# A change to a kernel

A Trainium2 kernel in Tile for eight cores. Each change is traced through the code before it is run; then its result is given, and at the end why.

## The inputs

From the reference program:

~~~python
D_MODEL = 1024
BATCH = 1
SEQ = 2048
DEPTH = 2
N_MIXERS = 2
N_A = (DEPTH + 1) // 2
N_B = DEPTH // 2
WIDTH = 3 * D_MODEL // 2
LRU_HEADS = 12
LRU_BLOCK = WIDTH // LRU_HEADS
CONV_A = 4
CONV_B = 3
LRU_C = 8.0
NORM_EPS = 1e-6
kernel_name = "hybrid_rglru_shortconv_trunk"
_drawn_inputs = setup_float32
def setup_float32(seed: int = 0) -> dict:
    key = jax.random.key(0)
    ks = jax.random.split(key, 16)
    f32 = jnp.float32
    x = jax.random.normal(ks[0], (BATCH, SEQ, D_MODEL), f32)
    norm_g = 1.0 + 0.02 * jax.random.normal(ks[1], (DEPTH, D_MODEL), f32)
    a_w_in = jax.random.normal(ks[2], (N_A, D_MODEL, 2 * WIDTH), f32) * D_MODEL ** -0.5
    a_conv_w = jax.random.normal(ks[3], (N_A, CONV_A, WIDTH), f32) * CONV_A ** -0.5
    a_conv_b = 0.02 * jax.random.normal(ks[4], (N_A, WIDTH), f32)
    a_gate_w = jax.random.normal(ks[5], (N_A, LRU_HEADS, LRU_BLOCK, 2 * LRU_BLOCK), f32) * LRU_BLOCK ** -0.5
    a_gate_b = 0.02 * jax.random.normal(ks[6], (N_A, LRU_HEADS, 2 * LRU_BLOCK), f32)
    a0 = jax.random.uniform(ks[7], (N_A, WIDTH), f32, minval=0.9, maxval=0.999)
    a_lambda = jnp.log(a0) - jnp.log1p(-a0)
    a_w_out = jax.random.normal(ks[8], (N_A, WIDTH, D_MODEL), f32) * WIDTH ** -0.5
    b_w_in = jax.random.normal(ks[9], (N_B, D_MODEL, 4 * WIDTH), f32) * D_MODEL ** -0.5
    b_conv_w = jax.random.normal(ks[10], (N_B, CONV_B, WIDTH), f32) * CONV_B ** -0.5
    b_w_out = jax.random.normal(ks[11], (N_B, WIDTH, D_MODEL), f32) * WIDTH ** -0.5
    final_g = 1.0 + 0.02 * jax.random.normal(ks[12], (D_MODEL,), f32)
    return {"x": x, "norm_g": norm_g, "a_w_in": a_w_in, "a_conv_w": a_conv_w,
            "a_conv_b": a_conv_b, "a_gate_w": a_gate_w, "a_gate_b": a_gate_b,
            "a_lambda": a_lambda, "a_w_out": a_w_out, "b_w_in": b_w_in,
            "b_conv_w": b_conv_w, "b_w_out": b_w_out, "final_g": final_g}
def setup_float32(seed=0):
    import zlib
    import numpy as np
    out = dict(_drawn_inputs(seed))
    spreads = {}
    factors = {'a_gate_b': 8.0, 'final_g': 2.887}
    for name, (base, spread) in spreads.items():
        noise = np.random.default_rng([zlib.crc32(name.encode()), seed]).standard_normal(out[name].shape)
        drawn = base * np.exp(spread * noise) if base else spread * noise
        out[name] = __import__('jax').numpy.asarray(drawn.astype(out[name].dtype))
    for name, factor in factors.items():
        out[name] = (out[name] * factor).astype(out[name].dtype)
    return out
def setup_inputs():
    return {k: jnp.asarray(v).astype(jnp.bfloat16) for k, v in setup_float32(0).items()}
~~~

## The kernel

This version passes the check below. Lines that stand in the diff are not repeated here, as marked.

~~~python
import concourse.bass as bass
import concourse.tile as tile
from concourse import mybir
from concourse.libnrt import (
    PhysicalAddress,
    get_dma_mask_from_physical,
    logical_to_physical_core_id,
)
F32 = mybir.dt.float32
BF = mybir.dt.bfloat16
ALU = mybir.AluOpType
AF = mybir.ActivationFunctionType
ENG = mybir.EngineType
GROUPS = [list(range(8))]
D = 1024
W = 1536
KD = 8
H = 12
P = 128
EPS = 1e-6
NP = 3
def input_shard_spec():
    return {}
def kernel(tc, ins, outs):
    nc = tc.nc
    V, S, G, T, SP = nc.vector, nc.scalar, nc.gpsimd, nc.tensor, nc.sync
    pid = nc.partition_id()
    x = ins["x"][0]
    w_in_a = ins["a_w_in"][0].rearrange("(k p) c -> p k c", p=P)
    w_out_a = ins["a_w_out"][0].rearrange("(k p) c -> p k c", p=P)
    w_in_b = ins["b_w_in"][0].rearrange("(k p) c -> p k c", p=P)
    w_out_b = ins["b_w_out"][0].rearrange("(k p) c -> p k c", p=P)
# ... lines 33 to 39 stand in the diff
        tc.manual_schedule(engines={ENG.PE, ENG.Activation, ENG.SP, ENG.DVE}),
    ):
        def bank(dtype=F32):
            return pp.tile([P, 512 if dtype == F32 else 1024], dtype, name="ps", tag="ps")
        ident = cp.tile([P, P], BF, name="ident")
        G.memset(ident[:], 0.0)
        G.affine_select(
            out=ident[:], in_=ident[:], compare_op=ALU.not_equal, fill=1.0, base=0,
            pattern=[[-1, P]], channel_multiplier=1,
        )
        nhalf = cp.tile([P, 1], F32, name="nhalf")
        V.memset(nhalf[:], -0.5)
# ... lines 52 to 82 stand in the diff
            if t0 is None:
                V.tensor_scalar(ms[:n], ss1, 1.0 / D, EPS, ALU.mult, ALU.add)
            else:
# ... lines 86 to 163 stand in the diff
            c0 = (h % 3) * P
            for k in range(KD):
# ... lines 166 to 179 stand in the diff
            for t in range(2):
# ... lines 181 to 196 stand in the diff
        af = [ap.tile([P, 6, 2], F32, name=f"af{g}") for g in range(2)]
        def emit_aend(g):
            h0, n = 6 * g, 6
            lg = tp.tile([P, 6, 2], F32, name="lg", tag="lg")
            V.scalar_tensor_tensor(
                lg[:], rsum[:, h0 : h0 + n, :], 128.0, spm4[:, h0 : h0 + n].unsqueeze(2).broadcast_to([P, n, 2]), ALU.add, ALU.mult
            )
            S.activation(csend[g][:, 0], lg[:], AF.Exp)
# ... lines 205 to 221 stand in the diff
                inc = cc.remote_dma_broadcast_einops(
                    crecv[g][:], csend[g][:].rearrange("p a h s -> p (a h s)"), remote_sem=rs, repeat="R p f -> S p R f"
                )
                cc.wait_inc(rs, inc, acquire=[crecv[g][:]])
        seq = [ap.tile([P, 2, 6, 17], F32, name=f"seq{g}") for g in range(2)]
        pre = [ap.tile([P, 6, 17], F32, name=f"pre{g}") for g in range(2)]
        for g in range(2):
            V.memset(seq[g][:], 0.0)
        def carry(g):
            h0, n = 6 * g, 6
            rv = crecv[g][:].rearrange("p r (a h s) -> p a h s r", a=2, h=n)
            for q in range(2):
                V.tensor_copy(seq[g][:, q, :, 1:17].rearrange("p h (s r) -> p h s r", s=2), rv[:, q])
            V.tensor_tensor_scan(
                pre[g][:].rearrange("p h c -> p (h c)"), seq[g][:, 0].rearrange("p h c -> p (h c)"),
                seq[g][:, 1].rearrange("p h c -> p (h c)"), 0.0, ALU.mult, ALU.add,
            )
            hin = tp.tile([P, n, 2], F32, name="hin", tag="hin")
            for s in range(2):
# ... lines 241 to 252 stand in the diff
            if 0 <= i - 1 < H:
# ... lines 254 to 270 stand in the diff
            for t in range(2):
                h = 2 * j + t
                for k in range(KD):
                    T.matmul(
                        ps[:, t * 256 : (t + 1) * 256], w_g[h // 3][:, k, (h % 3) * P : (h % 3 + 1) * P],
# ... lines 276 to 299 stand in the diff
            T.matmul(
                ps[:], y, wt[h // 3][:, h % 3, nn * 512 : (nn + 1) * 512],
                start=h == 0, stop=h == H - 1,
            )
        for h in range(6):
            for s in range(2):
                for nn in range(2):
                    mm_out(pso[s][nn], ya[:, h, s * P : (s + 1) * P], w_oa, h, nn)
        for s in range(2):
# ... lines 309 to 336 stand in the diff
        yb = [ap.tile([P, H, P], BF, name=f"yb{s}", tag=f"t{4+s}") for s in range(2)]
        V.memset(vrecv[0][:, 0, :], 0.0)
        def proj(ps, off, which, c, s):
# ... lines 340 to 346 stand in the diff
            for t in range(2):
# ... lines 348 to 355 stand in the diff
            )
        def halo(s):
            G.tensor_copy(vsend[s][:], vt[s][:, :, 128:130])
            with tc.collective(replica_groups=GROUPS, shared_outs=[vrecv[s][:, 1:9, :]], sems=1) as cc:
                (rs,) = cc.sems
                inc = cc.remote_dma_broadcast_einops(
                    vrecv[s][:, 1:9, :], vsend[s][:].rearrange("p h c -> p (h c)"), remote_sem=rs, repeat="R p f -> S p R f"
                )
                cc.wait_inc(rs, inc, acquire=[vrecv[s][:, 1:9, :]])
        def halo_in(s):
            if s == 1:
                V.tensor_copy(vrecv[1][:, 0, :], vrecv[0][:, 8, :])
            V.tensor_copy(
                vt[s][:, :, 0:2],
# ... lines 370 to 376 stand in the diff
        def bgg(s, j):
            ps = bank()
            for t in range(2):
# ... lines 380 to 386 stand in the diff
                yb[s][:, 2 * j : 2 * j + 2, :], sg[:].rearrange("p (t c) -> p t c", t=2),
# ... lines 388 to 426 stand in the diff
            cgxv(0, j)
            if j == 0:
                norm_b1(1)
        halo(0)
        norm_b2(1)
        for j in range(6):
            cgxv(1, j)
            if j == 0:
                halo_in(0)
            for c in range(max(0, 3 * j - 3), min(12, 3 * j)):
                conv_b(0, c)
        halo(1)
        for j in range(6):
            bgg(0, j)
            if j == 0:
                halo_in(1)
            for c in range(max(0, 3 * j - 3), min(12, 3 * j)):
                conv_b(1, c)
        emit_out(0)
        emit_ship(0)
        for j in range(6):
            bgg(1, j)
        emit_out(1)
        emit_ship(1)
~~~

## The check

Each version is built for the chip and then run in the instruction-level simulator with its race detector on. The run must end, and the outputs must be finite and agree with the reference within bounds. A version can fail by a data race, a semaphore race, a deadlock, NaN or inf, wrong values, a read of memory that it has not written, or a refusal by the build. The simulator fills memory that was never written with NaN and refuses most reads of bytes that still belong to an earlier tile. Tile gives a tile its slot at its first write; tiles of one tag take their slots in the order in which the code first writes them, while other ready work may be reordered; a deadlock over slots is found when the kernel is built.

## Change 1, to the kernel above

~~~diff
--- before.py
+++ after.py
@@ -33,7 +33,7 @@
     out = outs[0][0]
     with (
         tc.tile_pool(name="const", bufs=1) as cp,
-        tc.tile_pool(name="wts", bufs=12) as wp,
+        tc.tile_pool(name="wts", bufs=17) as wp,
         tc.tile_pool(name="act", bufs=1) as ap,
         tc.tile_pool(name="tmp", bufs=2) as tp,
         tc.tile_pool(name="psum", bufs=8, space=bass.MemoryType.PSUM) as pp,
@@ -52,31 +52,33 @@
         xs = [ap.tile([P, D], BF, name=f"x{s}") for s in range(2)]
         xh = ap.tile([8, D], BF, name="xh")
         V.memset(xh[:], 0.0)
-        prm = cp.tile([112, P], BF, name="prm")
-        prm2 = cp.tile([36, P], BF, name="prm2")
+        prm_a = cp.tile([64, P], BF, name="prm_a")
+        prm_b = cp.tile([48, P], BF, name="prm_b")
+        prm_c = cp.tile([36, P], BF, name="prm_c")
         fg = cp.tile([P, D], BF, name="fg")
         for s in range(2):
             SP.dma_start(out=xs[s][:], in_=x[bass.ds(pid * 128 + s * 1024, 128), :])
-        SP.dma_start(out=prm[0:48, :], in_=ins["a_conv_w"][0].rearrange("k (h p) -> (k h) p", p=P))
-        S.dma_start(out=xh[4:8, :], in_=x[bass.ds(pid * 128 + 1020, 4), :])
-        S.dma_start(
+        SP.dma_start(
             out=xh[0:4, :], in_=x[bass.ds((pid + 7) % 8 * 128 + 124, 4), :], cond=pid > 0
         )
-        S.dma_start(out=prm[96:112, :], in_=ins["norm_g"].rearrange("l (k p) -> (l k) p", p=P))
-        S.dma_start(out=prm[84:96, :], in_=ins["a_lambda"][0].rearrange("(h p) -> h p", p=P))
-        G.dma_start(out=prm[60:84, :], in_=ins["a_gate_b"][0].rearrange("h (t p) -> (h t) p", p=P))
-        G.dma_start(out=prm[48:60, :], in_=ins["a_conv_b"][0].rearrange("(h p) -> h p", p=P))
-        G.dma_start(out=prm2[:, :], in_=ins["b_conv_w"][0].rearrange("k (h p) -> (k h) p", p=P))
+        S.dma_start(out=xh[4:8, :], in_=x[bass.ds(pid * 128 + 1020, 4), :])
+        S.dma_start(out=prm_a[0:16, :], in_=ins["norm_g"].rearrange("l (k p) -> (l k) p", p=P))
+        G.dma_start(out=prm_a[16:64, :], in_=ins["a_conv_w"][0].rearrange("k (h p) -> (k h) p", p=P))
+        G.dma_start(out=prm_b[36:48, :], in_=ins["a_lambda"][0].rearrange("(h p) -> h p", p=P))
+        G.dma_start(out=prm_b[12:36, :], in_=ins["a_gate_b"][0].rearrange("h (t p) -> (h t) p", p=P))
+        G.dma_start(out=prm_b[0:12, :], in_=ins["a_conv_b"][0].rearrange("(h p) -> h p", p=P))
+        G.dma_start(out=prm_c[:, :], in_=ins["b_conv_w"][0].rearrange("k (h p) -> (k h) p", p=P))
+        def wtile():
+            return wp.tile([P, 3072], BF, name="wt", tag="wt")
         def wchunk(src):
-            t = wp.tile([P, 3072], BF, name="wt", tag="wt")
+            t = wtile()
             SP.dma_start(out=t[:].rearrange("p (k c) -> p k c", k=src.shape[1]), in_=src)
             return t[:].rearrange("p (k c) -> p k c", k=src.shape[1])
+        diag2 = [wtile()[:].rearrange("p (h k c) -> p h k c", h=6, k=4) for _ in range(2)]
+        diag = lambda h: diag2[h // 6][:, h % 6]
         w_xb = [wchunk(w_in_a[:, :, W + 384 * j : W + 384 * (j + 1)]) for j in range(1)]
-        gw = cp.tile([P, H, 256], BF, name="gw")
-        SP.dma_start(out=gw[:], in_=ins["a_gate_w"][0].rearrange("h i o -> i h o"))
+        gw = wchunk(ins["a_gate_w"][0].rearrange("h i o -> i h o"))
         w_xb += [wchunk(w_in_a[:, :, W + 384 * j : W + 384 * (j + 1)]) for j in range(1, 4)]
-        w_g = [wchunk(w_in_a[:, :, 384 * j : 384 * (j + 1)]) for j in range(4)]
-        w_oa = [wchunk(w_out_a[:, 3 * j : 3 * j + 3, :]) for j in range(4)]
         def finish_rms(t0, ss1, n):
             ms = tp.tile([P, 1], F32, name="ms", tag="ms", bufs=3)
             iv = tp.tile([P, 1], F32, name="iv", tag="iv", bufs=3)
@@ -86,78 +88,82 @@
                 V.scalar_tensor_tensor(ms[:n], ss1, 1.0 / D, t0, ALU.mult, ALU.add)
             G.tensor_tensor(iv[:n], ms[:n], nhalf[:n], ALU.pow)
             return iv
-        junk = ap.tile([P, D], BF, name="junk")
-        junk2 = ap.tile([P, D], BF, name="junk2")
         def stat():
             return tp.tile([P, 1], F32, name="ss", tag="ss", bufs=6)
         warm = bank(BF)
-        for i in range(24):
+        for i in range(32):
             T.transpose(warm[:, 0:P], ident[:], ident[:])
-        hT = ap.tile([P, KD, 2, 132], BF, name="hT")
+        hT = ap.tile([P, KD, 2, 132], BF, name="hT", tag="hT")
         hrow = [ap.tile([n, D], BF, name=f"hr{i}", tag=f"hr{i}") for i, n in enumerate((P, P, 8))]
         st0, st1, st2 = stat(), stat(), stat()
-        S.activation(junk[:], xs[0][:], AF.Square, accum_out=st0[:])
-        V.scalar_tensor_tensor(junk2[:], xs[1][:], 1.0, xs[1][:], ALU.mult, ALU.mult, accum_out=st1[:])
-        S.activation(junk[:8], xh[:], AF.Square, accum_out=st2[:8])
+        S.activation(hrow[0][:], xs[0][:], AF.Square, accum_out=st0[:])
+        V.scalar_tensor_tensor(hrow[1][:], xs[1][:], 1.0, xs[1][:], ALU.mult, ALU.mult, accum_out=st1[:])
+        S.activation(hrow[2][:], xh[:], AF.Square, accum_out=st2[:8])
         iv0 = finish_rms(None, st0[:], P)
         iv1 = finish_rms(None, st1[:], P)
+        V.tensor_scalar(hrow[0][:], xs[0][:], iv0[:], None, ALU.mult)
         iv2 = finish_rms(None, st2[:8], 8)
-        V.tensor_scalar(hrow[0][:], xs[0][:], iv0[:], None, ALU.mult)
         V.tensor_scalar(hrow[1][:], xs[1][:], iv1[:], None, ALU.mult)
         V.tensor_scalar(hrow[2][:], xh[:], iv2[:8], None, ALU.mult)
-        pt = cp.tile([P, 112], F32, name="pt")
-        pt2 = cp.tile([P, 36], F32, name="pt2")
+        pt = cp.tile([P, 148], F32, name="pt")
         psp = bank(BF)
-        T.transpose(psp[:, 0:112], prm[:, :], ident[0:112, 0:112])
-        T.transpose(psp[:, 128:164], prm2[:, :], ident[0:36, 0:36])
-        V.tensor_copy(pt[:], psp[:, 0:112])
-        V.tensor_copy(pt2[:], psp[:, 128:164])
-        cba = lambda h: pt[:, 48 + h : 49 + h]
-        ng = lambda l, k: pt[:, 96 + 8 * l + k : 97 + 8 * l + k]
-        cwb = lambda h, k: pt2[:, k * 12 + h : k * 12 + h + 1]
-        psts = [bank(BF) for _ in range(3)]
+        T.transpose(psp[:, 0:64], prm_a[:, :], ident[0:64, 0:64])
+        V.tensor_copy(pt[:, 0:64], psp[:, 0:64])
+        ng = lambda l, k: pt[:, 8 * l + k : 8 * l + k + 1]
+        cba = lambda h: pt[:, 64 + h : 65 + h]
+        cwb = lambda h, k: pt[:, 112 + k * 12 + h : 113 + k * 12 + h]
+        psts = [bank(BF) for _ in range(4)]
+        trow = lambda k: psts[k // 4 * 2 + k % 2][:, (k % 4 // 2) * 264 : (k % 4 // 2 + 1) * 264]
         for s in range(3):
             for k in range(KD):
-                o = psts[k // 3][:, (k % 3) * 264 : (k % 3 + 1) * 264].rearrange("p (s c) -> p s c", s=2)
+                o = trow(k).rearrange("p (s c) -> p s c", s=2)
                 if s < 2:
                     T.transpose(o[:, s, 4:132], hrow[s][:, k * P : (k + 1) * P], ident[:])
                 else:
                     T.transpose(o[:, :, 0:4], hrow[2][:, k * P : (k + 1) * P], ident[0:8, 0:8])
         for k in range(KD):
-            src = psts[k // 3][:, (k % 3) * 264 : (k % 3 + 1) * 264]
             dst = hT[:, k].rearrange("p s c -> p (s c)")
             if k % 2 == 0:
-                V.tensor_scalar(dst, src, ng(0, k), None, ALU.mult)
+                V.tensor_scalar(dst, trow(k), ng(0, k), None, ALU.mult)
             else:
-                S.activation(dst, src, AF.Copy, scale=ng(0, k))
+                S.activation(dst, trow(k), AF.Copy, scale=ng(0, k))
+        psq = bank(BF)
+        T.transpose(psq[:, 0:48], prm_b[:, :], ident[0:48, 0:48])
+        T.transpose(psq[:, 48:84], prm_c[:, :], ident[0:36, 0:36])
+        V.tensor_copy(pt[:, 64:148], psq[:, 0:84])
         gbh = cp.tile([P, 24], F32, name="gbh")
-        V.tensor_scalar(gbh[:], pt[:, 60:84], 0.5, None, ALU.mult)
+        V.tensor_scalar(gbh[:], pt[:, 76:100], 0.5, None, ALU.mult)
         sp = cp.tile([P, H], F32, name="sp")
-        S.activation(sp[:], pt[:, 84:96], AF.Softplus, scale=-1.0)
+        S.activation(sp[:], pt[:, 100:112], AF.Softplus, scale=-1.0)
         sp2 = cp.tile([P, H], F32, name="sp2")
         spm4 = cp.tile([P, H], F32, name="spm4")
         V.tensor_scalar(sp2[:], sp[:], 2.0, None, ALU.mult)
         V.tensor_scalar(spm4[:], sp[:], -4.0, None, ALU.mult)
-        diag = cp.tile([P, H, 4, P], BF, name="diag")
-        cw_hk = pt[:, 0:48].rearrange("p (k h) -> p h k", k=4)
+        cw_hk = pt[:, 16:64].rearrange("p (k h) -> p h k", k=4)
+        ones = cp.tile([P, 1], F32, name="ones")
+        V.memset(ones[:], 1.0)
         def emit_diag(h0, n):
             for h in range(h0, h0 + n):
                 G.affine_select(
-                    out=diag[:, h], in_=cw_hk[:, h].unsqueeze(2).broadcast_to([P, 4, P]),
+                    out=diag(h), in_=cw_hk[:, h].unsqueeze(2).broadcast_to([P, 4, P]),
                     compare_op=ALU.is_equal, fill=0.0, base=0, pattern=[[0, 4], [-1, P]], channel_multiplier=1,
                 )
-        u = ap.tile([P, H, 256], BF, name="u", tag="t3")
-        ig = ap.tile([P, H, 256], BF, name="ig", tag="t2")
-        a = ap.tile([P, H, 2, 128], F32, name="a", tag="t6")
-        tz = ap.tile([P, H, 256], BF, name="tz", tag="t0")
-        st = ap.tile([P, H, 256], BF, name="st", tag="t1")
-        bt = ap.tile([P, H, 2, 128], BF, name="bt", tag="t4")
-        sil = ap.tile([P, H, 256], BF, name="sil", tag="t5")
-        ya = ap.tile([P, H, 256], BF, name="ya")
+        def big(name, tag):
+            return ap.tile([P, 3120], BF, name=name, tag=tag)
+        def big_a(name, tag):
+            return big(name, tag)[:, 0:3072].rearrange("p (h c) -> p h c", h=H)
+        u = big_a("u", "t0")
+        ig = big_a("ig", "t1")
+        tz = big_a("tz", "t2")
+        st = tz
+        bt = big_a("bt", "t3").rearrange("p h (s c) -> p h s c", s=2)
+        sil = big_a("sil", "t4")
+        ya = sil
+        a = ap.tile([P, 4096], F32, name="a", tag="t6")[:, 0:3072].rearrange("p (h s c) -> p h s c", h=H, s=2)
         rsum = ap.tile([P, H, 2], F32, name="rsum")
         f2 = lambda t, j: t[:, 2 * j : 2 * j + 2]
         fl = lambda v: v.rearrange("p h c -> p (h c)") if len(v.shape) == 3 else v.rearrange("p h s c -> p (h s c)")
-        xbs, rt = {}, {}
+        xbs, rt, it, l1 = {}, {}, {}, {}
         def emit_xb(h):
             ps = bank()
             wt = w_xb[h // 3]
@@ -166,14 +172,14 @@
                 T.matmul(ps[:, 0:264], wt[:, k, c0 : c0 + P], hT[:, k].rearrange("p s c -> p (s c)"), start=k == 0, stop=k == KD - 1)
             xbs[h] = tp.tile([P, 2, 132], BF, name="xbs", tag="xbs", bufs=3)
             dst = xbs[h][:].rearrange("p s c -> p (s c)")
-            if h < 2:
+            if h < 3:
                 S.activation(dst, ps[:, 0:264], AF.Copy)
             else:
                 V.tensor_copy(dst, ps[:, 0:264])
         def emit_conv(h):
             ps = bank()
             for k in range(4):
-                T.matmul(ps[:, 0:256], diag[:, h, k, :], xbs[h][:, :, k + 1 : k + 129], start=k == 0, stop=k == 3)
+                T.matmul(ps[:, 0:256], diag(h)[:, k, :], xbs[h][:, :, k + 1 : k + 129], start=k == 0, stop=k == 3)
             V.tensor_scalar(u[:, h, :], ps[:, 0:256], cba(h), None, ALU.add)
         def emit_gates(h):
             ps = bank()
@@ -181,16 +187,24 @@
                 T.matmul(ps[:, t * 256 : (t + 1) * 256], gw[:, h, t * P : (t + 1) * P], u[:, h, :], start=True, stop=True)
             if h % 2 == 0:
                 rt[h // 2] = tp.tile([P, 2, 2, 128], F32, name="rt", tag="rt", bufs=2)
+                it[h // 2] = tp.tile([P, 2, 256], F32, name="it", tag="it", bufs=3)
             r2 = rt[h // 2][:, h % 2].rearrange("p s c -> p (s c)")
             S.activation(r2, ps[:, 0:256], AF.Tanh, bias=gbh[:, 2 * h : 2 * h + 1], scale=0.5)
-            S.activation(ig[:, h, :], ps[:, 256:512], AF.Tanh, bias=gbh[:, 2 * h + 1 : 2 * h + 2], scale=0.5)
+            S.activation(it[h // 2][:, h % 2], ps[:, 256:512], AF.Tanh, bias=gbh[:, 2 * h + 1 : 2 * h + 2], scale=0.5)
             S.activation(tz[:, h, :], r2, AF.Tanh, scale=sp2[:, h : h + 1], bias=sp2[:, h : h + 1])
             S.activation(a[:, h].rearrange("p s c -> p (s c)"), r2, AF.Exp, scale=spm4[:, h : h + 1], bias=spm4[:, h : h + 1])
-        def emit_pair(j):
-            l1 = tp.tile([P, 2, 2, 64], F32, name="l1", tag="l1")
-            G.tensor_tensor(l1[:], rt[j][:, :, :, 0:64], rt[j][:, :, :, 64:128], ALU.add)
-            V.scalar_tensor_tensor(fl(f2(ig, j)), fl(f2(ig, j)), 1.0, fl(f2(u, j)), ALU.add, ALU.mult)
-            V.tensor_reduce(f2(rsum, j), l1[:], axis=mybir.AxisListType.X, op=ALU.add)
+            if h % 2 == 1:
+                j = h // 2
+                l1[j] = tp.tile([P, 2, 2, 64], F32, name="l1", tag="l1", bufs=3)
+                G.tensor_tensor(l1[j][:], rt[j][:, :, :, 0:64], rt[j][:, :, :, 64:128], ALU.add)
+                if j < 4:
+                    i1 = tp.tile([P, 512], BF, name="i1", tag="hf", bufs=3)
+                    G.tensor_scalar(i1[:], fl(it[j][:]), ones[:], ones[:], ALU.mult, ALU.add)
+                    G.tensor_tensor(fl(f2(ig, j)), i1[:], fl(f2(u, j)), ALU.mult)
+        def emit_red(j):
+            V.tensor_reduce(f2(rsum, j), l1[j][:], axis=mybir.AxisListType.X, op=ALU.add)
+        def emit_ig(j):
+            V.scalar_tensor_tensor(fl(f2(ig, j)), fl(it[j][:]), 1.0, fl(f2(u, j)), ALU.add, ALU.mult)
         CF = 6 * 4
         crecv = [ap.tile([P, 8, CF], F32, name=f"crecv{g}") for g in range(2)]
         csend = [ap.tile([P, 2, 6, 2], F32, name=f"csend{g}") for g in range(2)]
@@ -205,17 +219,21 @@
         def emit_sqrt(g):
             for j in range(NP * g, NP * g + NP):
                 S.activation(fl(f2(st, j)), fl(f2(tz, j)), AF.Sqrt, scale=0.25)
-        def chain1(j):
-            g = j // NP
-            o = 2 * j - 6 * g
-            pm = tp.tile([P, 512], BF, name="pm", tag="pm")
-            V.scalar_tensor_tensor(pm[:], fl(f2(a, j)), 1.0, fl(f2(st, j)), ALU.add, ALU.mult)
-            V.tensor_tensor(fl(f2(bt, j)), pm[:], fl(f2(ig, j)), ALU.mult)
+        pms, hls = {}, {}
+        def c1_pm(j):
+            pms[j] = tp.tile([P, 512], BF, name="pm", tag="pm")
+            V.scalar_tensor_tensor(pms[j][:], fl(f2(a, j)), 1.0, fl(f2(st, j)), ALU.add, ALU.mult)
+        def c1_bt(j):
+            g, o = j // NP, 2 * (j % NP)
+            V.tensor_tensor(fl(f2(bt, j)), pms[j][:], fl(f2(ig, j)), ALU.mult)
             V.tensor_copy(af[g][:, o : o + 2], f2(a, j)[:, :, :, 0])
             V.memset(f2(a, j)[:, :, :, 0], 0.0)
-            hl = tp.tile([P, 2, 2, 128], F32, name="hl", tag="hl", bufs=1)
-            V.tensor_tensor_scan(fl(hl[:]), fl(f2(a, j)), fl(f2(bt, j)), 0.0, ALU.mult, ALU.add)
-            V.tensor_copy(csend[g][:, 1, o : o + 2, :], hl[:, :, :, 127])
+        def c1_scan(j):
+            hls[j] = tp.tile([P, 2, 2, 128], F32, name="hl", tag="hl", bufs=1)
+            V.tensor_tensor_scan(fl(hls[j][:]), fl(f2(a, j)), fl(f2(bt, j)), 0.0, ALU.mult, ALU.add)
+        def c1_end(j):
+            g, o = j // NP, 2 * (j % NP)
+            V.tensor_copy(csend[g][:, 1, o : o + 2, :], hls[j][:, :, :, 127])
         def exchange(g):
             with tc.collective(replica_groups=GROUPS, shared_outs=[crecv[g][:]], sems=1) as cc:
                 (rs,) = cc.sems
@@ -241,12 +259,30 @@
                 V.tensor_copy(hin[:, :, s : s + 1], pre[g][:, :, bass.ds(pid + 8 * s, 1)])
             V.tensor_tensor(hin[:], hin[:], af[g][:], ALU.mult)
             V.tensor_tensor(bt[:, h0 : h0 + n, :, 0], bt[:, h0 : h0 + n, :, 0], hin[:], ALU.add)
+        hf = {}
         def chain2(j):
-            hf = tp.tile([P, 512], BF, name="hf", tag="hf")
-            V.tensor_tensor_scan(hf[:], fl(f2(a, j)), fl(f2(bt, j)), 0.0, ALU.mult, ALU.add)
-            V.tensor_tensor(fl(f2(ya, j)), hf[:], fl(f2(sil, j)), ALU.mult)
+            hf[j] = tp.tile([P, 512], BF, name="hf", tag="hf", bufs=3)
+            V.tensor_tensor_scan(hf[j][:], fl(f2(a, j)), fl(f2(bt, j)), 0.0, ALU.mult, ALU.add)
+        def emit_y(eng, j):
+            eng.tensor_tensor(fl(f2(ya, j)), hf[j][:], fl(f2(sil, j)), ALU.mult)
         emit_diag(0, 12)
-        bg = []
+        w_g = [wchunk(w_in_a[:, :, 384 * j : 384 * (j + 1)]) for j in range(4)]
+        w_oa = [wchunk(w_out_a[:, 3 * j : 3 * j + 3, :]) for j in range(4)]
+        w_b = {}
+        def load_b12(j):
+            w_b[1, j] = wchunk(w_in_b[:, :, W + 384 * j : W + 384 * (j + 1)])
+            w_b[2, j] = wchunk(w_in_b[:, :, 2 * W + 384 * j : 2 * W + 384 * (j + 1)])
+        for j in range(2):
+            load_b12(j)
+        extra = {
+            5: [(emit_red, 0)],
+            7: [(emit_red, 1)],
+            9: [(emit_red, 2), (emit_aend, 0)],
+            10: [(c1_pm, 0), (c1_bt, 0), (c1_pm, 1)],
+            11: [(c1_scan, 0), (c1_bt, 1)],
+            12: [(c1_pm, 2), (c1_end, 0), (c1_scan, 1)],
+            13: [(c1_bt, 2), (c1_end, 1), (c1_scan, 2), (c1_end, 2)],
+        }
         for i in range(H + 2):
             if i < H:
                 emit_xb(i)
@@ -254,17 +290,19 @@
                 emit_conv(i - 1)
             if 0 <= i - 2 < H:
                 emit_gates(i - 2)
-            if i - 3 > 0 and (i - 3) % 2 == 1:
-                emit_pair((i - 3) // 2)
             if i - 2 == 5:
                 emit_sqrt(0)
-            if i == 9:
-                emit_aend(0)
-            if i >= 10 and i - 10 < NP:
-                chain1(i - 10)
+            for f, arg in extra.get(i, []):
+                f(arg)
         exchange(0)
-        emit_pair(5)
+        emit_red(3)
+        emit_ig(4)
+        emit_red(4)
+        carry(0)
+        chain2(0)
+        emit_red(5)
         emit_aend(1)
+        emit_ig(5)
         emit_sqrt(1)
         for j in range(6):
             ps = bank()
@@ -276,24 +314,39 @@
                         hT[:, k, :, 4:132], start=k == 0, stop=k == KD - 1,
                     )
             S.activation(fl(f2(sil, j)), ps[:], AF.Silu)
-        w_b = {}
+        for j in (1, 2):
+            chain2(j)
+        for j in range(3):
+            emit_y(G, j)
+        c1_pm(3)
+        c1_bt(3)
+        c1_pm(4)
+        c1_scan(3)
+        c1_bt(4)
+        c1_pm(5)
+        c1_end(3)
+        c1_scan(4)
+        c1_bt(5)
+        c1_end(4)
+        c1_scan(5)
+        c1_end(5)
+        exchange(1)
+        carry(1)
+        chain2(3)
+        chain2(4)
+        emit_y(V, 3)
+        chain2(5)
+        emit_y(V, 4)
+        emit_y(V, 5)
+        fence = cp.tile([1, 8], F32, name="fence")
+        SP.dma_start(out=fence[:], in_=crecv[1][0:1, 7, 0:8])
+        for j in range(2, 4):
+            load_b12(j)
         for j in range(4):
-            w_b[1, j] = wchunk(w_in_b[:, :, W + 384 * j : W + 384 * (j + 1)])
-            w_b[2, j] = wchunk(w_in_b[:, :, 2 * W + 384 * j : 2 * W + 384 * (j + 1)])
-        for j in range(4):
+            w_b[3, j] = wchunk(w_in_b[:, :, 3 * W + 384 * j : 3 * W + 384 * (j + 1)])
             w_b[0, j] = wchunk(w_in_b[:, :, 384 * j : 384 * (j + 1)])
-            w_b[3, j] = wchunk(w_in_b[:, :, 3 * W + 384 * j : 3 * W + 384 * (j + 1)])
         w_ob = [wchunk(w_out_b[:, 3 * j : 3 * j + 3, :]) for j in range(4)]
         SP.dma_start(out=fg[:], in_=ins["final_g"][:].unsqueeze(0).broadcast_to([P, D]))
-        carry(0)
-        for j in range(3, 6):
-            chain1(j)
-        exchange(1)
-        for j in range(3):
-            chain2(j)
-        carry(1)
-        for j in range(3, 6):
-            chain2(j)
         x1 = [ap.tile([P, D], F32, name=f"x1_{s}") for s in range(2)]
         pso = [[bank() for _ in range(2)] for _ in range(2)]
         def mm_out(ps, y, wt, h, nn):
@@ -309,28 +362,39 @@
             for h in range(6, 12):
                 for nn in range(2):
                     mm_out(pso[s][nn], ya[:, h, s * P : (s + 1) * P], w_oa, h, nn)
-        hT2 = [ap.tile([P, KD, P], BF, name=f"hT2_{s}") for s in range(2)]
-        def residual_stats(ps, src, dst):
-            sa, sb, t0 = stat(), stat(), stat()
-            V.tensor_tensor(dst[:, 0:512], ps[0][:], src[:, 0:512], ALU.add)
-            S.activation(junk[:, 0:512], dst[:, 0:512], AF.Square, accum_out=sa[:])
-            V.tensor_tensor(dst[:, 512:1024], ps[1][:], src[:, 512:1024], ALU.add)
-            S.activation(junk[:, 512:1024], dst[:, 512:1024], AF.Square, accum_out=sb[:])
-            V.tensor_scalar(t0[:], sa[:], 1.0 / D, EPS, ALU.mult, ALU.add)
-            return finish_rms(t0[:], sb[:], P)
+        hT2 = ap.tile([P, 2, KD, 132], BF, name="hT2", tag="hT")
+        def residual_stats(ps, src, dst, junk, gain=None):
+            ssq = [stat(), stat()]
+            t0 = stat()
+            for nn in range(2):
+                sl = slice(nn * 512, (nn + 1) * 512)
+                V.tensor_tensor(dst[:, sl], ps[nn][:], src[:, sl], ALU.add)
+                S.activation(junk[:, sl], dst[:, sl], AF.Square, accum_out=ssq[nn][:])
+                if gain is not None:
+                    V.tensor_tensor(gain[nn][:], dst[:, sl], fg[:, sl], ALU.mult)
+                if nn == 0:
+                    V.tensor_scalar(t0[:], ssq[0][:], 1.0 / D, EPS, ALU.mult, ALU.add)
+            return finish_rms(t0[:], ssq[1][:], P)
         def norm_b1(s):
-            iv = residual_stats(pso[s], xs[s], x1[s])
-            V.tensor_scalar(hrow[s][:], x1[s][:], iv[:], None, ALU.mult)
+            iv = residual_stats(pso[s], xs[s], x1[s], hrow[s])
+            V.tensor_scalar(hrow[s][:, 0:512], x1[s][:, 0:512], iv[:], None, ALU.mult)
+            S.activation(hrow[s][:, 512:1024], x1[s][:, 512:1024], AF.Copy, scale=iv[:])
         def norm_b2(s):
-            pst = bank(BF)
+            pb = [bank(BF) for _ in range(4)]
+            tr = lambda k: pb[k // 4 * 2 + k % 2][:, (k % 4 // 2) * P : (k % 4 // 2 + 1) * P]
             for k in range(KD):
-                T.transpose(pst[:, k * P : (k + 1) * P], hrow[s][:, k * P : (k + 1) * P], ident[:])
+                T.transpose(tr(k), hrow[s][:, k * P : (k + 1) * P], ident[:])
             for k in range(KD):
                 if k % 2 == 0:
-                    V.tensor_scalar(hT2[s][:, k, :], pst[:, k * P : (k + 1) * P], ng(1, k), None, ALU.mult)
+                    V.tensor_scalar(hT2[:, s, k, 0:P], tr(k), ng(1, k), None, ALU.mult)
                 else:
-                    S.activation(hT2[s][:, k, :], pst[:, k * P : (k + 1) * P], AF.Copy, scale=ng(1, k))
-        vt = [ap.tile([P, H, 130], BF, name=f"vt{s}", tag=f"t{s}") for s in range(2)]
+                    S.activation(hT2[:, s, k, 0:P], tr(k), AF.Copy, scale=ng(1, k))
+        vt2 = big("vt", "t0")
+        cv2 = big("cv", "t1")
+        yb2 = big("yb", "t2")
+        vt = [vt2[:, 1560 * s : 1560 * (s + 1)].rearrange("p (h c) -> p h c", h=H) for s in range(2)]
+        cv = [cv2[:, 1536 * s : 1536 * (s + 1)].rearrange("p (h c) -> p h c", h=H) for s in range(2)]
+        yb = [yb2[:, 1536 * s : 1536 * (s + 1)].rearrange("p (h c) -> p h c", h=H) for s in range(2)]
         vsend = [ap.tile([P, H, 2], BF, name=f"vsend{s}") for s in range(2)]
         vrecv = [ap.tile([P, 9, H * 2], BF, name=f"vrecv{s}") for s in range(2)]
         cv = [ap.tile([P, H, P], BF, name=f"cv{s}", tag=f"t{2+s}") for s in range(2)]
@@ -340,7 +404,7 @@
             for k in range(KD):
                 T.matmul(
                     ps[:, off : off + P], w_b[which, c // 3][:, k, (c % 3) * P : (c % 3 + 1) * P],
-                    hT2[s][:, k, :], start=k == 0, stop=k == KD - 1,
+                    hT2[:, s, k, 0:P], start=k == 0, stop=k == KD - 1,
                 )
         def cgxv(s, j):
             ps = bank()
@@ -348,8 +412,8 @@
                 proj(ps, t * P, 1, 2 * j + t, s)
             for t in range(2):
                 proj(ps, 256 + t * P, 2, 2 * j + t, s)
-            cg = tp.tile([P, 256], BF, name="cg", tag="cg")
-            S.activation(cg[:], ps[:, 0:256], AF.Copy)
+            cg = tp.tile([P, 512], BF, name="cg", tag="pm")[:, 0:256]
+            S.activation(cg, ps[:, 0:256], AF.Copy)
             V.tensor_tensor(
                 vt[s][:, 2 * j : 2 * j + 2, 2:130], cg[:].rearrange("p (t c) -> p t c", t=2),
                 ps[:, 256:512].rearrange("p (t c) -> p t c", t=2), ALU.mult,
@@ -370,7 +434,7 @@
                 vrecv[s][:, bass.ds(pid, 1), :].rearrange("p o (h c) -> p (o h) c", c=2),
             )
         def conv_b(s, c):
-            c1 = tp.tile([P, P], F32, name="c1", tag="c1")
+            c1 = tp.tile([P, 256], F32, name="c1", tag="l1", bufs=3)[:, 0:P]
             S.activation(c1[:], vt[s][:, c, 0:128], AF.Copy, scale=cwb(c, 0))
             V.scalar_tensor_tensor(c1[:], vt[s][:, c, 1:129], cwb(c, 1), c1[:], ALU.mult, ALU.add)
             V.scalar_tensor_tensor(cv[s][:, c, :], vt[s][:, c, 2:130], cwb(c, 2), c1[:], ALU.mult, ALU.add)
@@ -380,7 +444,7 @@
                 proj(ps, 256 + t * P, 3, 2 * j + t, s)
             for t in range(2):
                 proj(ps, t * P, 0, 2 * j + t, s)
-            sg = tp.tile([P, 256], BF, name="sg", tag="sg", bufs=3)
+            sg = tp.tile([P, 512], BF, name="sg", tag="hf", bufs=3)[:, 0:256]
             S.activation(sg[:], ps[:, 256:512], AF.Silu)
             V.tensor_tensor(sg[:], sg[:], ps[:, 0:256], ALU.mult)
             V.tensor_tensor(
@@ -388,39 +452,38 @@
                 cv[s][:, 2 * j : 2 * j + 2, :], ALU.mult,
             )
         fin = [ap.tile([P, D], BF, name=f"fin{s}", tag=f"hr{s}") for s in range(2)]
-        gat = [ap.tile([P, 8, D], BF, name="gat0", tag="t6")] * 2
+        gat = ap.tile([P, 8, D], BF, name="gat", tag="t6")
         def emit_out(s):
             ps = [bank() for _ in range(2)]
             for nn in range(2):
                 for h in range(H):
                     mm_out(ps[nn], yb[s][:, h, :], w_ob, h, nn)
-            x2 = x1[s]
-            iv = residual_stats(ps, x1[s], x2)
-            for nn in range(2):
-                sl = slice(nn * 512, (nn + 1) * 512)
-                V.tensor_tensor(x2[:, sl], x2[:, sl], fg[:, sl], ALU.mult)
-            for nn in range(2):
-                sl = slice(nn * 512, (nn + 1) * 512)
-                V.tensor_scalar(fin[s][:, sl], x2[:, sl], iv[:], None, ALU.mult)
+            xg = [tp.tile([P, 512], F32, name=f"xg{nn}", tag="it", bufs=3) for nn in range(2)]
+            iv = residual_stats(ps, x1[s], x1[s], fin[s], gain=xg)
+            V.tensor_scalar(fin[s][:, 0:512], xg[0][:], iv[:], None, ALU.mult)
+            S.activation(fin[s][:, 512:1024], xg[1][:], AF.Copy, scale=iv[:])
+        SENDERS = (1, 2, 3, 4, 5, 6, 7)
         def emit_ship(s):
-            buf = gat[s]
-            with tc.collective(replica_groups=GROUPS, shared_outs=[buf[:]], sems=1, alternate_barrier_sems=True) as cc:
-                (rs,) = cc.sems
+            with tc.collective(replica_groups=GROUPS, shared_outs=[gat[:]], sems=8, alternate_barrier_sems=True) as cc:
                 for arm in tc.SwitchCoreId([ENG.Pool]):
                     me = arm.logical % 8
+                    if me == 0:
+                        cc.wait_entry_barrier(synchronizes=[gat[:, 0]])
+                        for r in SENDERS:
+                            cc.wait_inc(cc.sems[r], 8, acquire=[gat[:, r]])
+                        continue
                     root = logical_to_physical_core_id(arm.logical - me, arm.node_id_4, trn_type="TRN2")
                     pa = PhysicalAddress.from_phys(root, node_id=arm.node_id_4)
                     mask = get_dma_mask_from_physical(arm.pa.phys, root)
                     es = [e for e in range(16) if mask >> e & 1][:8]
                     cc.remote_dma(
-                        buf[:, me, :], fin[s][:], remote_sem=rs, pid=pa.pnc, routing_id=pa.rid,
+                        gat[:, me, :], fin[s][:], remote_sem=cc.sems[me], pid=pa.pnc, routing_id=pa.rid,
                         dma_engine_mask=sum(1 << e for e in es),
                     )
-                    if me == 0:
-                        cc.wait_inc(rs, 64, acquire=[buf[:]])
-            SP.dma_start(
-                out=out[s * 1024 : (s + 1) * 1024, :].rearrange("(r p) d -> p r d", p=P), in_=buf[:], cond=pid < 1
-            )
+            rows = out[s * 1024 : (s + 1) * 1024, :].rearrange("(r p) d -> p r d", p=P)
+            SP.dma_start(out=rows[:, 0], in_=fin[s][:], cond=pid < 1)
+            for r in SENDERS:
+                SP.dma_start(out=rows[:, r], in_=gat[:, r], cond=pid < 1)
         norm_b1(0)
         norm_b2(0)
         for j in range(6):
~~~

### Trace

1. Inventory in diff order.
- Pools: `wts` goes from 12 to 17 slots of 6144 B.
- Parameters: `prm`/`prm2` become `prm_a`, `prm_b`, `prm_c`; `pt` grows to 148 columns.
- Weights: `diag2` and `gw` move into tag `wt`; `w_g` and `w_oa` load later.
- Norm: `junk` goes away and `hrow` takes its place; `trow` uses four banks.
- Layer A: `big` tiles t0 to t4; `st = tz`, `ya = sil`; `it`, `l1`, `i1`, `hf` get three slots; `chain1` is split and reordered through `extra`.
- Exchange: `carry(0)` moves earlier; a `fence` DMA is added.
- Layer B: `hT2` on tag hT, `vt2`/`cv2`/`yb2` views, `xg` on tag `it`, `cg`/`sg`/`c1` on shared tags.
- Ship: eight semaphores, seven senders, per-sender output DMAs.

2. Parameter columns. `prm_a[0:16]` is norm_g, and `ng` reads column 8l+k. `prm_a[16:64]` is conv_w, and `cw_hk` reads `pt[:, 16:64]`. From `prm_b`, conv_b lands at 64:76, gate_b at 76:100 and lambda at 100:112. `prm_c` sits at psq 48:84, hence pt 112:148, which `cwb` reads from 112. All indices agree. `psq` is written before the copy that fills 64:148, and `gbh` and `sp` come after it.

3. PSUM transposes. `trow(7)` is bank 3, offset 264; its s=1 slice starts at (264+132+4)*2 = 800 B, a multiple of 4, with an even run of 128. The halo writes two runs of 4. The Trainium skill says a 2-byte transpose writes aligned pairs, and even runs starting on 4-byte boundaries land correctly. `psq[:, 48:84]` starts at byte 96 and has 36 elements, so it is sound too.

4. Do the weight slots deadlock? Written order: w_xb0, gw, w_xb1-3 (5), diag (7), w_g (11), w_oa (15), two `load_b12` (19). Tiles 18 and 19 need two releases; `w_xb[0]` is last read by `emit_xb(2)`, and no earlier PE work needs tiles 18 or 19. After the fence, 16 more make 35. Tile 31, the last `w_b[0, ...]`, needs 14 releases: 11 from layer A projections plus three of `w_oa`, all before `bgg`. Tile 35, the last `w_ob`, needs 18: 15 plus three of the early `w_b`, released during `cgxv(1, ...)`. `emit_out` comes later in PE order, so no cycle exists. `fg` follows `w_ob` on SP and is first read in `emit_out`.

5. Small tags, by trip. `l1[0..5]` are written at i=3,5,7,9,11,13; reductions 0, 1, 2 run at 5, 7, 9, so l1[3], l1[4], l1[5] each find a slot. `it[3]` waits on Pool reading it[0]; `it[5]` needs it[2], which Pool frees. pm2 at i=12 needs pm0, which `c1_bt(0)` freed at i=10. `hl` has one slot: at i=12 `c1_end(0)` precedes `c1_scan(1)`; at i=13 `c1_end(1)` precedes `c1_scan(2)`. The second half keeps end before the next scan. `hf` 3, 4, 5 need hf 0, 1, 2, freed by `emit_y(G, j)`, emitted earlier.

6. Is `a` zeroed before it is consumed? `c1_bt` copies column 0 to `af`, then memsets. `c1_pm(j)` precedes `c1_bt(j)` on every trip, so it uses the original decay. `emit_aend(0)` at i=9 follows red 0, 1, 2; `emit_aend(1)` follows red 3, 4, 5. `exchange(0)` follows `c1_end(2)`, and `exchange(1)` follows `c1_end(5)`. `carry(0)` blocks DVE on data every core sends without needing its later DVE work.

7. Aliases. Sqrt runs in place on `tz` for j 0..2 at i=7, after `emit_gates(5)`; 3..5 run after all gates. `ya = sil` is an exact in-place multiply. For j<4 `ig` comes from Pool as it*1+1, then times u; 4 and 5 come from `emit_ig` before `c1_bt(4)`. `ones` is written by `V.memset`.

8. The old lines `cv = [ap.tile(... tag=f"t{2+s}")` and `yb = [... tag=f"t{4+s}")` remain after the new views and rebind both names. Does that break anything? `cv2` and `yb2` are then never written, so they take no slot. cv0 follows `tz` on t2, cv1 follows `bt` on t3, yb0 follows `sil` on t4, and yb1 adds tag t5 of 3072 B. Every earlier tenant has its last read before those first writes: tz in `c1_pm(5)`, bt in `chain2(5)`, ya in the output matmuls. Indexing `cv[s][:, c, :]` fits. The cost is space.

9. Space in bytes, rounded to 32.
- const: 256+32+768+2048+608+96+192+32+32 = 4064.
- wts: 17*6144 = 104448.
- act: xs 4096, xh 2048, hT 4224, hr 6144, t0-t4 31200, t5 3072, t6 16384, rsum 96, crecv 1536, csend 192, af 128, seq 1664, pre 832, x1 8192, vsend 128, vrecv 896; total 80832.
- tmp: small stats 384, xbs 1632, rt 4096, it 6144, l1 3072, hf 3072, lg 128, pm 2048, hl 2048, hin 128; total 22752.
- Sum 212096. The Trainium skill's SBUF page gives 224 KiB less 16 KiB scratch, about 208 KiB. It fits by about 700 B, with little room to spare.

10. Layer B. `hT2` replaces `hT` after the `w_g` matmuls. `hrow[s]` is Square scratch and is then overwritten. `fin` follows `hrow` on hr{s} after `norm_b2`. `xg` is 2048 B, equal to `it`. In `emit_out` the gain product reads `dst` after the add, and `fg` is loaded. PSUM: pso takes four banks, and `norm_b2(0)` takes four after pso[0] is read; eight suffice.

11. Ship. Each sender r writes `gat[:, r]` with eight engines and `remote_sem=cc.sems[me]`; the root waits for 8 on `cc.sems[r]`, the old 64 divided by eight senders. One semaphore per sender means that within one ship no other sender's increment can meet a wait. Root's own block comes from `fin[0]` or `fin[1]`; `gat[:, 0]` is never read. Reuse of `gat` for s=1 is covered by `shared_outs=[gat[:]]` and the entry barrier that the senders wait for; the root arm needs `cc.wait_entry_barrier` now that it sends nothing. That builder call's internals are not printed.

12. Fence. `SP.dma_start(out=fence[:], in_=crecv[1][0:1, 7, 0:8])` reads bytes acquired in `exchange(1)`, 32 B into 32 B; it merely delays SP.

13. Weighing. No certain fault was met. The riskiest new access is the remote write into a reused `gat`, closed by the entry barrier and the per-sender `wait_inc`. The residual risk is the margin of about 700 B, caused by the leftover t5. A pass is the forecast.

Verdict before the run: it passes the check (chance of passing: 69 in 100).

### Result

The version passed the check.

## Why change 1 passed

A near version deadlocked:

~~~text
concourse.bass_interp.DeadlockException: Deadlock detected!
Tile wt_143 (needed by I-310, InstTensorScalarAffineSelect from kernel.py::155) is waiting for a slot of tag 'wt' (without tag= or offset=, a tile's tag is its name) of pool 'wts' (bufs=17); all of that tag's slots are held by wt_145, wt_147, wt_149, wt_151, wt_153, wt_155, wt_157, wt_159, wt_161, wt_163, wt_165, wt_167, wt_169, wt_171, wt_173, wt_175, wt_177.
If the tiles on a line above must be live at the same time, raise bufs= for their tag or give some of them another tag.
[cut]
~~~

From that version to this one:

~~~diff
--- before.py
+++ after.py
@@ -80,12 +80,4 @@
         gw = wchunk(ins["a_gate_w"][0].rearrange("h i o -> i h o"))
         w_xb += [wchunk(w_in_a[:, :, W + 384 * j : W + 384 * (j + 1)]) for j in range(1, 4)]
-        w_g = [wchunk(w_in_a[:, :, 384 * j : 384 * (j + 1)]) for j in range(4)]
-        w_oa = [wchunk(w_out_a[:, 3 * j : 3 * j + 3, :]) for j in range(4)]
-        w_b = {}
-        def load_b12(j):
-            w_b[1, j] = wchunk(w_in_b[:, :, W + 384 * j : W + 384 * (j + 1)])
-            w_b[2, j] = wchunk(w_in_b[:, :, 2 * W + 384 * j : 2 * W + 384 * (j + 1)])
-        for j in range(2):
-            load_b12(j)
         def finish_rms(t0, ss1, n):
             ms = tp.tile([P, 1], F32, name="ms", tag="ms", bufs=3)
@@ -275,4 +267,12 @@
             eng.tensor_tensor(fl(f2(ya, j)), hf[j][:], fl(f2(sil, j)), ALU.mult)
         emit_diag(0, 12)
+        w_g = [wchunk(w_in_a[:, :, 384 * j : 384 * (j + 1)]) for j in range(4)]
+        w_oa = [wchunk(w_out_a[:, 3 * j : 3 * j + 3, :]) for j in range(4)]
+        w_b = {}
+        def load_b12(j):
+            w_b[1, j] = wchunk(w_in_b[:, :, W + 384 * j : W + 384 * (j + 1)])
+            w_b[2, j] = wchunk(w_in_b[:, :, 2 * W + 384 * j : 2 * W + 384 * (j + 1)])
+        for j in range(2):
+            load_b12(j)
         extra = {
             5: [(emit_red, 0)],
~~~

The most fragile point is the slot order of tag `wt`. By Tile's rule a tile takes its slot at its first write, so the two `diag2` tiles take theirs in `emit_diag(0, 12)`, not at `wtile()`.

In the passing version, five weight chunks come first (`w_xb[0]`, `gw`, three more `w_xb`), then the two diag tiles (7), `w_g` (11), `w_oa` (15) and four tiles from `load_b12` (19). With 17 slots only the last two must wait, and `emit_xb(2)` and `emit_xb(5)` free `w_xb[0]` and `w_xb[1]`.

The near version moved the `w_g`, `w_oa` and `load_b12` writes ahead: 5 + 4 + 4 + 4 = 17. The message lists exactly 17 holders, wt_145 to wt_177, and a waiting affine select, I-310, needing wt_143; that is a `diag2` tile. On PE, `emit_conv(0)` needs diag and stands before `emit_xb(2)`, which is the last reader of `w_xb[0]`. `ENG.PE` is listed in `manual_schedule`, so PE likely keeps that order; no slot can then be freed. Moving these loads after `emit_diag(0, 12)` breaks the cycle.

On a chip. No chip run of this version is shown, and a pass in the simulator leaves that open.

The trace in hindsight. The forecast was right. Step 4 decided it: it counted tiles by first write and put "diag (7)" before `w_g`, so of the first 19 tiles only 18 and 19 wait, on releases that need neither. Recounted, its 19, 31 and 35 tiles and its 14 and 18 releases hold, as do the 212096 B total and the margin of about 700 B of step 9. It did not say that the placement after `emit_diag` is what matters, and step 13 called the `gat` write the riskiest access; the near run shows the slot order was the tight place. The result settles that the space fits and that the ship stage passes in the simulator. Step 11 rested on the unprinted internals of `cc.wait_entry_barrier`, and says so.

To carry over. When a tile shares a tag with prefetched weights, count slots in order of first writes, and check that the prefetches written before it cannot fill every slot whose release needs that tile.
